# Filler PE transposes in the routing section between the output projection and the first expert block

A Trainium2 kernel in raw Bass, reviewed for correctness before it was run.

## The reference

~~~python
import math
import jax, jax.numpy as jnp
from jax import lax
import numpy as np
D_MODEL = 1024
BATCH = 1
SEQ = 512
DEPTH = 1
CHUNK = 64
MIX_WIDTH = D_MODEL
ATTN_WIDTH = MIX_WIDTH // 2
ATTN_HEAD_DIM = 64
ATTN_HEADS = ATTN_WIDTH // ATTN_HEAD_DIM
ATTN_KV_HEADS = max(1, ATTN_HEADS // 4)
ATTN_GROUP = ATTN_HEADS // ATTN_KV_HEADS
WINDOW = 128
WIN_CHUNKS = WINDOW // CHUNK
DN_WIDTH = MIX_WIDTH - ATTN_WIDTH
DN_HEAD_DIM = 128
DN_HEADS = DN_WIDTH // DN_HEAD_DIM
DN_CONV_WIDTH = 4
N_EXPERTS = 32
TOP_K = 4
D_FF = D_MODEL
SWIGLU_LIMIT = 7.0
SWIGLU_ALPHA = 1.702
MOE_BLOCK = 128
NORM_EPS = 1e-6
IN_SIZES = (ATTN_HEADS * ATTN_HEAD_DIM, ATTN_KV_HEADS * ATTN_HEAD_DIM, ATTN_KV_HEADS * ATTN_HEAD_DIM,
            DN_WIDTH, DN_WIDTH, DN_WIDTH, DN_WIDTH, DN_HEADS, DN_HEADS)
IN_WIDTH = sum(IN_SIZES)
IN_SPLITS = tuple(int(s) for s in np.cumsum(IN_SIZES)[:-1])
kernel_name = "hybrid_swa_sink_gdn_moe_block"
def rms_norm(x, w):
    xf = x.astype(jnp.float32)
    y = xf * lax.rsqrt(jnp.mean(xf * xf, axis=-1, keepdims=True) + NORM_EPS)
    return (y * w.astype(jnp.float32)).astype(x.dtype)
def l2_norm(x):
    return x * lax.rsqrt(jnp.sum(x * x, axis=-1, keepdims=True) + NORM_EPS)
def swa_sink_attention(q, k, v, sinks):
    Bsz, S = q.shape[0], q.shape[1]
    nc = S // CHUNK
    qc = q.reshape(Bsz, nc, CHUNK, ATTN_KV_HEADS, ATTN_GROUP, ATTN_HEAD_DIM)
    kc = k.reshape(Bsz, nc, CHUNK, ATTN_KV_HEADS, ATTN_HEAD_DIM)
    vc = v.reshape(Bsz, nc, CHUNK, ATTN_KV_HEADS, ATTN_HEAD_DIM)
    def band(t):
        parts = [jnp.pad(t, ((0, 0), (j, 0), (0, 0), (0, 0), (0, 0)))[:, :nc]
                 for j in range(WIN_CHUNKS - 1, -1, -1)]
        return jnp.concatenate(parts, axis=2)
    kb, vb = band(kc), band(vc)
    shift = jnp.repeat(jnp.arange(WIN_CHUNKS - 1, -1, -1), CHUNK)
    valid = jnp.arange(nc)[:, None] >= shift[None, :]
    s = jnp.einsum('bnqhgd,bnkhd->bnhgqk', qc, kb).astype(jnp.float32) * (ATTN_HEAD_DIM ** -0.5)
    s = jnp.where(valid[None, :, None, None, None, :], s, -jnp.inf)
    sink = jnp.broadcast_to(
        sinks.astype(jnp.float32).reshape(ATTN_KV_HEADS, ATTN_GROUP)[None, None, :, :, None, None],
        s.shape[:-1] + (1,))
    p = jax.nn.softmax(jnp.concatenate([s, sink], axis=-1), axis=-1)[..., :-1]
    o = jnp.einsum('bnhgqk,bnkhd->bnqhgd', p.astype(v.dtype), vb)
    return o.reshape(Bsz, S, ATTN_HEADS * ATTN_HEAD_DIM)
def causal_depthwise_conv(x, w):
    return lax.conv_general_dilated(
        x, w[:, None, :].astype(x.dtype), window_strides=(1,),
        padding=[(DN_CONV_WIDTH - 1, 0)], dimension_numbers=('NWC', 'WIO', 'NWC'),
        feature_group_count=x.shape[-1])
def chunked_gated_delta_rule(q, k, v, g, beta):
    Bsz, S, H, Dk = q.shape
    Dv = v.shape[-1]
    nc = S // CHUNK
    def chunks(t):
        return jnp.moveaxis(t.reshape((Bsz, nc, CHUNK, H) + t.shape[3:]), 3, 1)
    q = chunks(q) * (Dk ** -0.5)
    k = chunks(k)
    v = chunks(v)
    beta = chunks(beta)
    g = jnp.cumsum(chunks(g), axis=-1)
    tri = jnp.tril(jnp.ones((CHUNK, CHUNK), dtype=bool))
    tri_strict = jnp.tril(jnp.ones((CHUNK, CHUNK), dtype=bool), -1)
    decay = jnp.exp(jnp.where(tri, g[..., :, None] - g[..., None, :], -jnp.inf))
    k_beta = k * beta[..., None]
    lower = jnp.where(tri_strict, jnp.einsum('bhncd,bhnsd->bhncs', k_beta, k) * decay, 0.0)
    eye = jnp.eye(CHUNK, dtype=jnp.float32)
    rhs = jnp.concatenate([v * beta[..., None], k_beta * jnp.exp(g)[..., None]], axis=-1)
    sol = lax.linalg.triangular_solve(lower + eye, rhs, left_side=True, lower=True,
                                      unit_diagonal=True)
    u, w = sol[..., :Dv], sol[..., Dv:]
    intra = jnp.where(tri, jnp.einsum('bhncd,bhnsd->bhncs', q, k) * decay, 0.0)
    q_decayed = q * jnp.exp(g)[..., None]
    g_last = g[..., -1]
    k_to_end = k * jnp.exp(g_last[..., None] - g)[..., None]
    def step(state, xs):
        q_c, k_c, u_c, w_c, intra_c, gl_c = xs
        v_new = u_c - jnp.einsum('bhck,bhkv->bhcv', w_c, state)
        o_c = (jnp.einsum('bhck,bhkv->bhcv', q_c, state)
               + jnp.einsum('bhcs,bhsv->bhcv', intra_c, v_new))
        state = state * jnp.exp(gl_c)[..., None, None] + jnp.einsum('bhck,bhcv->bhkv', k_c, v_new)
        return state, o_c
    xs = tuple(jnp.moveaxis(t, 2, 0) for t in (q_decayed, k_to_end, u, w, intra, g_last))
    state0 = jnp.zeros((Bsz, H, Dk, Dv), jnp.float32)
    _, o = lax.scan(step, state0, xs)
    return jnp.transpose(o, (1, 0, 3, 2, 4)).reshape(Bsz, S, H, Dv)
def gated_deltanet(dq, dk, dv, dz, db, da, conv_w, a_log, dt_bias, out_norm_w):
    Bsz, S = dq.shape[0], dq.shape[1]
    qkv = jax.nn.silu(causal_depthwise_conv(jnp.concatenate([dq, dk, dv], axis=-1), conv_w))
    q, k, v = jnp.split(qkv.astype(jnp.float32), 3, axis=-1)
    hs = (Bsz, S, DN_HEADS, DN_HEAD_DIM)
    q = l2_norm(q.reshape(hs))
    k = l2_norm(k.reshape(hs))
    v = v.reshape(hs)
    beta = jax.nn.sigmoid(db.astype(jnp.float32))
    g = -jnp.exp(a_log.astype(jnp.float32)) * jax.nn.softplus(
        da.astype(jnp.float32) + dt_bias.astype(jnp.float32))
    o = chunked_gated_delta_rule(q, k, v, g, beta)
    o = rms_norm(o, out_norm_w) * jax.nn.silu(dz.astype(jnp.float32).reshape(hs))
    return o.reshape(Bsz, S, DN_WIDTH).astype(dq.dtype)
def clamped_swiglu_expert(xb, w_gu, b_gu, w_down, b_down):
    gu = xb @ w_gu + b_gu
    gate = jnp.minimum(gu[:, :D_FF], SWIGLU_LIMIT)
    up = jnp.clip(gu[:, D_FF:], -SWIGLU_LIMIT, SWIGLU_LIMIT)
    act = (up + 1.0) * (gate * jax.nn.sigmoid(gate * SWIGLU_ALPHA))
    return act @ w_down + b_down
def moe_ffn(h, router_w, router_b, w_gu, b_gu, w_down, b_down):
    Bsz, S, D = h.shape
    T = Bsz * S
    P = T * TOP_K
    ht = h.reshape(T, D)
    logits = (ht @ router_w).astype(jnp.float32) + router_b.astype(jnp.float32)
    top_val, top_idx = lax.top_k(logits, TOP_K)
    gates = jax.nn.softmax(top_val, axis=-1)
    pair_expert = top_idx.reshape(P).astype(jnp.int32)
    pair_token = jnp.arange(P, dtype=jnp.int32) // TOP_K
    pair_gate = gates.reshape(P)
    order = jnp.argsort(pair_expert)
    sorted_expert = pair_expert[order]
    counts = jnp.bincount(pair_expert, length=N_EXPERTS)
    padded = (counts + MOE_BLOCK - 1) // MOE_BLOCK * MOE_BLOCK
    start = jnp.cumsum(counts) - counts
    pstart = jnp.cumsum(padded) - padded
    dest = pstart[sorted_expert] + jnp.arange(P, dtype=jnp.int32) - start[sorted_expert]
    n_rows = P + N_EXPERTS * MOE_BLOCK
    n_blocks = n_rows // MOE_BLOCK
    row_token = jnp.zeros((n_rows,), jnp.int32).at[dest].set(pair_token[order])
    row_gate = jnp.zeros((n_rows,), jnp.float32).at[dest].set(pair_gate[order])
    block_expert = jnp.minimum(
        jnp.searchsorted(jnp.cumsum(padded), jnp.arange(n_blocks) * MOE_BLOCK, side='right'),
        N_EXPERTS - 1).astype(jnp.int32)
    xb = ht[row_token].reshape(n_blocks, MOE_BLOCK, D)
    def run_block(args):
        xb_i, e = args
        return clamped_swiglu_expert(xb_i, w_gu[e], b_gu[e], w_down[e], b_down[e])
    yb = lax.map(run_block, (xb, block_expert)).reshape(n_rows, D)
    y = jnp.zeros((T, D), jnp.float32).at[row_token].add(yb.astype(jnp.float32) * row_gate[:, None])
    return y.reshape(Bsz, S, D).astype(h.dtype)
def setup_inputs(seed: int = 0) -> dict:
    key = jax.random.key(seed)
    ks = jax.random.split(key, 18)
    f32 = jnp.float32
    L = DEPTH
    nrm = lambda k, s: jax.random.normal(k, s, f32)
    x = nrm(ks[0], (BATCH, SEQ, D_MODEL))
    norm_mix_w = 1.0 + 0.02 * nrm(ks[1], (L, D_MODEL))
    w_in = nrm(ks[2], (L, D_MODEL, IN_WIDTH)) * D_MODEL ** -0.5
    attn_q_norm_w = 1.0 + 0.02 * nrm(ks[3], (L, ATTN_HEAD_DIM))
    attn_k_norm_w = 1.0 + 0.02 * nrm(ks[4], (L, ATTN_HEAD_DIM))
    attn_sinks = 0.5 * nrm(ks[5], (L, ATTN_HEADS))
    dn_conv_w = nrm(ks[6], (L, DN_CONV_WIDTH, 3 * DN_WIDTH)) * DN_CONV_WIDTH ** -0.5
    dn_a_log = jnp.log(jax.random.uniform(ks[7], (L, DN_HEADS), f32, 1.0, 16.0))
    dt = jnp.exp(jax.random.uniform(ks[8], (L, DN_HEADS), f32, math.log(1e-3), math.log(1e-1)))
    dn_dt_bias = dt + jnp.log(-jnp.expm1(-dt))
    dn_out_norm_w = 1.0 + 0.02 * nrm(ks[9], (L, DN_HEAD_DIM))
    w_out = nrm(ks[10], (L, MIX_WIDTH, D_MODEL)) * MIX_WIDTH ** -0.5
    norm_ffn_w = 1.0 + 0.02 * nrm(ks[11], (L, D_MODEL))
    router_w = nrm(ks[12], (L, D_MODEL, N_EXPERTS)) * D_MODEL ** -0.5
    router_b = 0.01 * nrm(ks[13], (L, N_EXPERTS))
    expert_w_gate_up = nrm(ks[14], (L, N_EXPERTS, D_MODEL, 2 * D_FF)) * D_MODEL ** -0.5
    expert_b_gate_up = 0.01 * nrm(ks[15], (L, N_EXPERTS, 2 * D_FF))
    expert_w_down = nrm(ks[16], (L, N_EXPERTS, D_FF, D_MODEL)) * D_FF ** -0.5
    expert_b_down = 0.01 * nrm(ks[17], (L, N_EXPERTS, D_MODEL))
    return {"x": x, "norm_mix_w": norm_mix_w, "w_in": w_in, "attn_q_norm_w": attn_q_norm_w,
            "attn_k_norm_w": attn_k_norm_w, "attn_sinks": attn_sinks, "dn_conv_w": dn_conv_w,
            "dn_a_log": dn_a_log, "dn_dt_bias": dn_dt_bias, "dn_out_norm_w": dn_out_norm_w,
            "w_out": w_out, "norm_ffn_w": norm_ffn_w, "router_w": router_w, "router_b": router_b,
            "expert_w_gate_up": expert_w_gate_up, "expert_b_gate_up": expert_b_gate_up,
            "expert_w_down": expert_w_down, "expert_b_down": expert_b_down}
def reference(x, norm_mix_w, w_in, attn_q_norm_w, attn_k_norm_w, attn_sinks, dn_conv_w,
              dn_a_log, dn_dt_bias, dn_out_norm_w, w_out, norm_ffn_w, router_w, router_b,
              expert_w_gate_up, expert_b_gate_up, expert_w_down, expert_b_down):
    Bsz, S, _ = x.shape
    h = x
    for l in range(DEPTH):
        u = rms_norm(h, norm_mix_w[l])
        proj = u @ w_in[l]
        aq, ak, av, dq, dk, dv, dz, db, da = jnp.split(proj, IN_SPLITS, axis=-1)
        aq = rms_norm(aq.reshape(Bsz, S, ATTN_HEADS, ATTN_HEAD_DIM), attn_q_norm_w[l])
        ak = rms_norm(ak.reshape(Bsz, S, ATTN_KV_HEADS, ATTN_HEAD_DIM), attn_k_norm_w[l])
        av = av.reshape(Bsz, S, ATTN_KV_HEADS, ATTN_HEAD_DIM)
        attn_out = swa_sink_attention(aq, ak, av, attn_sinks[l])
        dn_out = gated_deltanet(dq, dk, dv, dz, db, da, dn_conv_w[l], dn_a_log[l],
                                dn_dt_bias[l], dn_out_norm_w[l])
        h = h + jnp.concatenate([attn_out, dn_out], axis=-1) @ w_out[l]
        h = h + moe_ffn(rms_norm(h, norm_ffn_w[l]), router_w[l], router_b[l],
                        expert_w_gate_up[l], expert_b_gate_up[l],
                        expert_w_down[l], expert_b_down[l])
    return h
_drawn_inputs = setup_inputs
def setup_inputs(seed=0):
    import zlib
    import numpy as np
    out = dict(_drawn_inputs(seed))
    spreads = {}
    factors = {'attn_q_norm_w': 5.147,
     'attn_k_norm_w': 6.252,
     'attn_sinks': 8.0,
     'expert_b_gate_up': 8.0,
     'expert_b_down': 8.0,
     'dn_out_norm_w': 2.697,
     'router_b': 3.101}
    for name, (base, spread) in spreads.items():
        noise = np.random.default_rng([zlib.crc32(name.encode()), seed]).standard_normal(out[name].shape)
        drawn = base * np.exp(spread * noise) if base else spread * noise
        out[name] = __import__('jax').numpy.asarray(drawn.astype(out[name].dtype))
    for name, factor in factors.items():
        out[name] = (out[name] * factor).astype(out[name].dtype)
    return out
~~~

## The kernel before

This version passed the check below.

Parts that the change does not touch are left out, as marked.

~~~python
from contextlib import ExitStack
import numpy as np
import concourse.bass as bass
from concourse import mybir
from concourse.alu_op_type import AluOpType as ALU
ACT = mybir.ActivationFunctionType
AX = mybir.AxisListType
F32 = mybir.dt.float32
I32 = mybir.dt.int32
U32 = mybir.dt.uint32
P = 128
D = 1024
S = 512
NT = S // P
KD = D // P
HA, DH, KV = 8, 64, 2
HP = HA // KV
CH = 64
NCH = S // CH
HD = 4
NE, TOPK = 32, 4
EPS = 1e-6
BT = 32
MAXB = S * TOPK // BT + NE
QW = 256
ROWS = S * 4
PAD_ROW = ROWS
NC = QW // 32
LIMIT, ALPHA = 7.0, 1.702
SLABS = [(0, 256), (256, 256), (512, 256), (2304, 260), (2564, 260)] + [(768 + 256 * i, 256) for i in range(6)]
SLABW = 260
NSL = 3
TOKU = 5 * NT
CHU = 12
LEVELS = [2, 4, 8, 16, 32, 64]
def hybrid_block(nc, x, norm_mix_w, w_in, qn_w, kn_w, sinks, conv_w, a_log, dt_bias, out_norm_w, w_out,
                 norm_ffn_w, router_w, router_b, w_gu, b_gu, w_dn, b_dn, out):
    ctx = ExitStack()
    with ctx:
        def sb(name, cols, dt=F32):
            return ctx.enter_context(nc.sbuf_tensor(name, [P, cols], dt))
        sems = {}
        def S_(name):
            if name not in sems:
                sems[name] = ctx.enter_context(nc.semaphore(name))
            return sems[name]
        acc_d = out.rearrange("t (j n) -> (t j) n", j=4)
        hn_d = nc.dram_tensor("hn_scratch", (ROWS, QW), F32).ap()
        WE = [sb("W0", 24576), sb("W1", 24576)]
        W0, W1 = WE
        GUW = [w[:, 0:16384].rearrange("p (k n) -> p k n", k=KD) for w in WE]
        DNW = [w[:, 16384:24576].rearrange("p (k n) -> p k n", k=KD) for w in WE]
        ident = sb("ident", P)
        XG = sb("XG", QW)
        XT = sb("XT", 2 * P)
        GU = sb("GU", 2 * QW)
        SIG = sb("SIG", QW)
        AT = sb("AT", 2 * P)
        Y = sb("Y", QW)
        BGU = [sb("BGU0", 2 * QW), sb("BGU1", 2 * QW)]
        BDN = [sb("BDN0", QW), sb("BDN1", QW)]
        IDX = sb("IDX", MAXB + 1, U32)
        IDXC = sb("IDXC", 2, U32)
        IDXS = sb("IDXS", 1, U32)
        LASTB = sb("LASTB", NE + 1, I32)
        GATE = sb("GATE", 4 * TOPK)
        SM = sb("SM", 416)
        def small(at, n):
            return SM[:, at:at + n]
        SSX, RSX = small(0, 4), small(4, 4)
        SSA, RNA = small(8, 40), small(48, 40)
        MXS, MNEG, ESK, DEN, RDEN = [small(88 + 4 * i, 4) for i in range(5)]
        SKT = small(108, 4)
        KWT = small(112, 64)
        AL, DTB = small(176, 4), small(180, 4)
        GV, SPT, SPM = small(184, 16), small(200, 16), small(216, 16)
        BETA = small(232, 16)
        GC, GLC = small(248, 16), small(264, 16)
        NGC = small(200, 16)
        EG, EGD, EGL = small(280, 16), small(296, 16), small(312, 16)
        SSQ, RSQ = small(328, 32), small(360, 32)
        SSO, RSO = small(392, 16), small(392, 16)
        SSH, RSH = small(408, 4), small(412, 4)
        FWT = small(112, KD)
        X = W0[:, 0:4096].rearrange("p (t n) -> p t n", t=NT)
        CV = [W0[:, 512 * i:512 * i + 512] for i in range(2)]
        SG = [W0[:, 1024 + 512 * i:1536 + 512 * i] for i in range(2)]
        ST = [W0[:, 2048 + 512 * i:2560 + 512 * i] for i in range(2)]
        SGZ = [W0[:, 3072:3584], W0[:, 3584:4096]]
        UT = W0[:, 4096:8192].rearrange("p (k n) -> p k n", k=KD)
        SL = [W0[:, 8192 + i * KD * SLABW:8192 + (i + 1) * KD * SLABW].rearrange("p (k n) -> p k n", k=KD) for i in range(NSL)]
        AQ = W0[:, 14432:17504].rearrange("p (t n) -> p t n", t=NT)
        QNT = W0[:, 17504:19552].rearrange("p (c h q) -> p c h q", c=NCH, h=HP)
        KNT = W0[:, 19552:20064]
        AVS = W0[:, 20064:20448].rearrange("p (i n) -> p i n", i=3)
        MSK = [W0[:, 20480 + P * i:20608 + P * i] for i in range(7)]
        TRIU = W0[:, 21376:21504]
        ONES = W0[:, 21504:21632]
        NEGM = W0[:, 21632:21760]
        STATE = W0[:, 21760:22272]
        WO1 = W0[:, 16384:20480].rearrange("p (k n) -> p k n", k=4)
        QTM, KTM, VTM = [W1[:, 2048 * i:2048 * i + 2048].rearrange("p (t h n) -> p t h n", t=NT, h=HD)
                         for i in range(3)]
        OB = W1[:, 4096:6144].rearrange("p (t n) -> p t n", t=NT)
        WO0 = W1[:, 0:4096].rearrange("p (k n) -> p k n", k=4)
        DZ = W1[:, 6144:8224].rearrange("p (t n) -> p t n", t=NT)
        CAT = W1[:, 20480:24576].rearrange("p (k n) -> p k n", k=KD)
# ... lines 108 to 114 left out
        B = [{n: slot(i, c) for i, n in enumerate(names)} for c in range(NT)]
        for b in B:
            b.update(INT=b["KH"], CT=b["KB"], P1=b["QN"], USOL=b["QE"], U=b["KHT"], T=b["KBT"], WT=b["QNT"], VN=b["DEC"])
        STATES = [STATE, B[0]["T"]]
        QNB = [W1[:, 8224 + 640 * i:8864 + 640 * i] for i in range(2)]
        PB = [W1[:, 9504 + 512 * i:10016 + 512 * i] for i in range(2)]
        PT = W1[:, 10528:11040]
        SQA = W1[:, 11040:11680]
        NW = W1[:, 11680:12704]
        CWR = W1[0:48, 12704:12832]
        CW = W0[:, 23808:23856]
        ZNW = W0[:, 23856:23984]
        SQD = SGZ
        HNT = [W1[:, 4096 + D * i:4096 + D * i + D].rearrange("p (k n) -> p k n", k=KD) for i in range(2)]
        HN = [W1[:, 6144 + D * i:6144 + D * i + D] for i in range(2)]
        H = [W1[:, at:at + D] for at in (9216, 10240, 11264, 8192)]
        FW = W0[:, 22272:23296]
        RW = W0[:, 23296:23552].rearrange("p (k n) -> p k n", k=KD)
        RB = W0[:, 23552:23584]
        LG = W0[:, 23584:23712].rearrange("p (t n) -> p t n", t=NT)
        MX8 = W0[:, 23712:23744].rearrange("p (t n) -> p t n", t=NT)
        MI8 = W0[:, 23744:23776].bitcast(U32).rearrange("p (t n) -> p t n", t=NT)
        MIF = W0[:, 23776:23808].rearrange("p (t n) -> p t n", t=NT)
        RT = W0[:, 20480:22272]
        OH = RT[:, 0:512].rearrange("p (t k e) -> p t k e", t=NT, k=TOPK)
        MASK = RT[:, 512:640].rearrange("p (t e) -> p t e", t=NT)
        IO32 = RT[:, 640:672]
        IOB = RT[:, 800:800 + MAXB + 1]
        ONE32 = RT[:, 900:932]
        STRU = RT[:, 932:1060]
        ONER = RT[:, 1060:1188]
        TOKM = RT[:, 1188:1192]
        PJ, PM4 = RT[:, 1192:1193], RT[:, 1193:1194]
        PJI, PMI = RT[:, 1194:1195].bitcast(I32), RT[:, 1195:1196].bitcast(I32)
        LPAD = RT[:, 1428:1428 + MAXB + 1]
        RK, TPOS, BLK = [RT[:, 1196 + 16 * i:1212 + 16 * i] for i in range(3)]
        RKI = RT[:, 1276:1292].bitcast(I32)
        NBF, BEF, BSF = [RT[:, 1292 + 32 * i:1324 + 32 * i] for i in range(3)]
        NBI = RT[:, 1388:1420].bitcast(I32)
        GSUM, GREC = RT[:, 1420:1424], RT[:, 1424:1428]
        MSUM = RT[:, 1556:1620].rearrange("p (t e) -> p t e", t=2)
        BASE = RT[:, 1620:1748].rearrange("p (t e) -> p t e", t=NT)
        LISTS = W1[:, 20480:24576]
        OHB = LISTS[:, 0:512].rearrange("p (t k e) -> p t k e", t=NT, k=TOPK)
# ... lines 159 to 161 left out
        GATEB = ident[:, 0:MAXB + 1]
        XGV = XG[:, :].rearrange("p (f c) -> p c f", c=NC)
        XTV = XT[:, :].rearrange("p (c f) -> p c f", c=NC)
        ACTV = GU[:, 0:QW].rearrange("p (f c) -> p c f", c=NC)
        ATV = AT[:, :].rearrange("p (c f) -> p c f", c=NC)
        PS = [ctx.enter_context(nc.psum_tensor(f"PS{i}", [P, 512], F32))[:, :] for i in range(4)]
        PSC = ctx.enter_context(nc.psum_tensor("PSC", [P, 2, 512], F32))
        PS += [PSC[:, 0, :], PSC[:, 1, :]]
        PS += [ctx.enter_context(nc.psum_tensor(f"PS{i}", [P, 512], F32))[:, :] for i in (6, 7)]
        PA = PS[0:2]
        TA, TB, AO, XP = PS[2], PS[3], PS[6], PS[7]
        RANKS = PS[6][:, 0:NT * NE].rearrange("p (t e) -> p t e", t=NT)
        COUNT = PS[7][:, 0:NE]
        LISTP, GATEP = PS[3][:, 0:MAXB + 1], PS[2][:, 0:MAXB + 1]
        LGP = [PS[5][:, 0:NE], PS[4][:, 0:NE]]
        GPS, DPS, RPS = PS[0], PS[1][:, 0:QW], PS[6][:, 0:P]
# ... lines 178 to 193 left out
        NORM_AT = {6: (0,), 7: (1,), 8: (2,), 9: (3, 4), 10: (5, 6, 7)}
        EARLY = 11
# ... lines 196 to 295 left out
        def _(g):
            g.memset(XG[:, :], 0.0).then_inc(S_("xg_zeroed"), 1)
            g.memset(ident[:, :], 0.0).then_inc(S_("p_a"), 1)
            g.memset(ONES, 1.0).then_inc(S_("ones"), 1)
            for b in BGU + BDN:
# ... lines 301 to 303 left out
            g.wait_ge(S_("p_a"), 3)
            g.affine_select(out=ident[:, :], in_=ident[:, :], compare_op=ALU.not_equal, fill=1.0, base=0,
                            pattern=[[-1, P]], channel_multiplier=1).then_inc(S_("ident"), 1)
            g.affine_select(out=TRIU, in_=TRIU, compare_op=ALU.is_ge, fill=0.0, base=0,
                            pattern=[[1, P]], channel_multiplier=-1).then_inc(S_("tri"), 1)
            g.affine_select(out=NEGM, in_=NEGM, compare_op=ALU.is_ge, fill=-1e30, base=0,
                            pattern=[[1, P]], channel_multiplier=-1).then_inc(S_("tri"), 1)
            for i, s in enumerate([1] + LEVELS):
# ... lines 312 to 315 left out
                g.wait_ge(S_("p_b"), 4 * i + 2)
                g.affine_select(out=odd, in_=odd, compare_op=ALU.is_ge, fill=0.0, base=0,
                                pattern=[[-2 * s, P // (2 * s)], [0, s]], channel_multiplier=1).then_inc(S_("p_b"), 1)
                g.wait_ge(S_("p_b"), 4 * i + 3)
                g.affine_select(out=odd, in_=odd, compare_op=ALU.is_ge, fill=0.0, base=s - 1,
                                pattern=[[2 * s, P // (2 * s)], [0, s]], channel_multiplier=-1).then_inc(S_("p_b"), 1)
            g.wait_ge(S_("att_out"), NCH)
# ... lines 323 to 353 left out
            g.wait_ge(S_("consts"), 7)
            g.affine_select(out=STRU, in_=STRU, compare_op=ALU.is_gt, fill=0.0, base=0,
                            pattern=[[1, P]], channel_multiplier=-1).then_inc(S_("consts"), 1)
            g.wait_ge(S_("mask"), 2)
# ... lines 358 to 598 left out
        def _(pe):
            def mm(o, l, r, st, sp_):
                return pe.matmul(o, l, r, start=st, stop=sp_)
            pe.wait_ge(S_("ident"), 1)
            def u_transposes(t):
                pe.wait_ge(S_("u_ready"), t + 1)
                for half in range(2):
# ... lines 606 to 608 left out
                    for j in range(4):
                        k = 4 * half + j
                        last = pe.transpose(PS[2 + half][:, j * P:(j + 1) * P], X[:, t, k * P:(k + 1) * P], ident[:, :])
                    last.then_inc(S_("ut_ps"), 1)
            def bank_free(n):
# ... lines 614 to 620 left out
            def tok_unit(n):
# ... lines 622 to 631 left out
                if t == NT - 1:
                    pe.transpose(TB[:, 0:P], ident[:, :], ident[:, :]).then_inc(S_("slab_used"), 1)
            u_transposes(0)
            for n in range(TOKU):
# ... lines 636 to 646 left out
            pe.wait_ge(S_("par_in"), 16 * 8)
            pe.transpose(XP[:, 0:48], CWR, ident[0:48, 0:48]).then_inc(S_("cw_ps"), 1)
            conv_unit(0)
            def qk_transposes(t):
# ... lines 651 to 654 left out
                for h in range(4):
                    pe.transpose(TA[:, h * P:(h + 1) * P], q[:, h * P:(h + 1) * P], ident[:, :])
                pe.transpose(TB[:, 0:P], q[:, 512:640], ident[:, :]).then_inc(S_("qk_ps"), 1)
            qk_transposes(0)
            qk_transposes(1)
            pe.wait_ge(S_("kt_ready"), 2)
            pe.wait_ge(S_("avs_in"), 16 * 6)
            def headwise(bank, sem, l, r):
# ... lines 663 to 665 left out
                last.then_inc(S_(sem), 1)
            def dt(c, i, n, ready, count):
                m = 4 * c + i
                pe.wait_ge(S_(ready), count)
                if m >= 2:
                    pe.wait_ge(S_("dt_ready"), m - 1)
                for h in range(HD):
                    last = pe.transpose(PS[4 + m % 2][:, h * P:(h + 1) * P], B[c][n][:, h * P:(h + 1) * P], ident[:, :])
                last.then_inc(S_("dt_ps"), 1)
            def li(c):
# ... lines 676 to 692 left out
            for i in range(CHU + 2):
                if i < CHU:
                    if i:
                        conv_unit(i)
                    if i % 2:
                        pe.transpose(TB[:, 0:P], ident[:, :], ident[:, :]).then_inc(S_("slab_used"), 1)
                if 2 <= i < NCH + 2:
                    n = i - 2
# ... lines 701 to 730 left out
                if 1 <= i <= NCH:
# ... lines 732 to 738 left out
                    for g in range(4):
                        last = pe.transpose(TA[0:k, g * P:(g + 1) * P], PB[n % 2][:, g * P:g * P + k], ident[:, :])
                    last.then_inc(S_("pt_ps"), 1)
                if 2 <= i:
# ... lines 743 to 748 left out
                    for t in range(NT):
                        last = pe.transpose(XP[:, t * P:(t + 1) * P], ST[u % 2][:, t * P:(t + 1) * P], ident[:, :])
                    last.then_inc(S_("st_ps"), 1)
                if i == EARLY + 1:
                    pe.wait_ge(S_("att_out"), NCH)
                    prepare(0)
                if i == EARLY + 2:
                    prepare(1)
            for c in range(2, NT):
                prepare(c)
            li(NT - 1)
            def t0(c):
                pe.wait_ge(S_("u_init"), c + 1)
                if c >= 2:
                    pe.wait_ge(S_("t_ready"), c - 1)
                for h in range(HD):
                    hs = slice(h * P, (h + 1) * P)
                    last = pe.transpose(PS[c % 2][:, hs], B[c]["U"][:, hs], ident[:, :])
                last.then_inc(S_("t0_ps"), 1)
            t0(0)
            t0(1)
            pe.wait_ge(S_("dt_ready"), 4 * NT)
            pe.wait_ge(S_("dsub"), NT)
            STEPS = len(LEVELS) * NT
            def corners(lv):
                return [(b, b + 32, 32) for b in (0, 64)] if lv == 4 else [(0, 64, 64)]
            for m in range(STEPS + 1):
                if m < STEPS:
                    b, lv, bank = B[m % NT], m // NT, PS[4 + m % 2]
                    if m >= NT:
                        pe.wait_ge(S_("t_upd"), m - NT + 1)
                    else:
                        pe.wait_ge(S_("t_ready"), m + 1)
                    if lv < 4:
                        pe.wait_ge(S_("ct"), m + 1)
                        for h in range(HD):
                            last = mm(compact(bank, lv)[:, h], b["CT"][:, h * P:(h + 1) * P], even(b["T"], lv)[:, h], True, True)
                    else:
                        for h in range(HD):
                            for at, to, s in corners(lv):
                                last = pe.matmul(bank[to:to + s, h * s:h * s + s], b["LT"][at:at + s, h * P + to:h * P + to + s],
                                                 b["T"][at:at + s, h * P + at:h * P + at + s], start=True, stop=True,
                                                 tile_position=(at, to), skip_group_check=True)
                    last.then_inc(S_("p1_ps"), 1)
                if m >= 1:
                    n = m - 1
                    b, lv, bank = B[n % NT], n // NT, PS[6 - 6 * (n % 2)]
                    pe.wait_ge(S_("p1_ready"), n + 1)
                    if n >= NT:
                        pe.wait_ge(S_("u_upd"), n - NT + 1)
                    if n == 1:
                        pe.wait_ge(S_("t_ready"), 3)
                    if n >= 2:
                        if n - 2 < 5 * NT:
                            pe.wait_ge(S_("t_upd"), n - 1)
                        else:
                            pe.wait_ge(S_("u_upd"), n - 1)
                    if lv < 4:
                        for h in range(HD):
                            last = mm(bank[:, h * 64:h * 64 + 64], b["U"][:, h * P:(h + 1) * P], b["P1"][:, h * 64:h * 64 + 64], True, True)
                    elif lv == 4:
                        for h in range(HD):
                            for at, to, s in corners(lv):
                                last = pe.matmul(bank[to:to + s, h * s:h * s + s], b["U"][to:to + s, h * P + to:h * P + to + s],
                                                 b["P1"][to:to + s, h * s:h * s + s], start=True, stop=True,
                                                 tile_position=(to, to), skip_group_check=True)
                    else:
                        for h in range(HD):
                            last = pe.matmul(bank[0:64, h * 64:h * 64 + 64], b["P1"][64:P, h * 64:h * 64 + 64],
                                             b["U"][64:P, h * P + 64:h * P + P], start=True, stop=True,
                                             tile_position=(64, 0), skip_group_check=True)
                    last.then_inc(S_("p2_ps"), 1)
                if m < 2:
                    t0(m + 2)
            def uw(c):
                pe.wait_ge(S_("u_upd"), (len(LEVELS) - 1) * NT + c + 1)
                pe.wait_ge(S_("uw") if c else S_("li"), 2 * c if c else 2 * NT)
                pe.wait_ge(S_("vb_ready"), c + 1)
                headwise(PS[2], "uw_ps", B[c]["U"], B[c]["VB"])
                headwise(PS[3], "uw_ps", B[c]["KBEG"], B[c]["U"])
            def dcat(c):
                pe.wait_ge(S_("dn_out"), c + 1)
                if c >= 2:
                    pe.wait_ge(S_("dcat"), c - 1)
                for h in range(HD):
                    last = pe.transpose(PS[2 + c % 2][:, h * P:(h + 1) * P], OB[:, c, h * P:(h + 1) * P], ident[:, :])
                last.then_inc(S_("dcat_ps"), 1)
            early = [(half, k) for half in range(2) for k in range(4)]
            def early_outproj(count):
                for _ in range(count):
                    half, k = early.pop(0)
                    mm(PS[half], CAT[:, k, 0:P], WO0[:, k, half * 512:half * 512 + 512], k == 0, False)
            pe.wait_ge(S_("wo_in"), 16 * 3)
            uw(0)
            uw(1)
            pe.wait_ge(S_("u_upd"), len(LEVELS) * NT)
            for c in range(NT):
                b, state = B[c], STATES[c % 2]
                if c:
                    pe.wait_ge(S_("uw"), 2 * c + 2)
                    pe.wait_ge(S_("state"), c)
                    headwise(PS[7], "ws_ps", b["WT"], state)
                early_outproj(2 if c == 0 else 1)
                pe.wait_ge(S_("vnew"), c + 1)
                if c < NT - 1:
                    headwise(PS[5], "kv_ps", b["KTE"], b["VN"])
                if c >= 2:
                    pe.wait_ge(S_("o_evac"), c - 1)
                for h in range(HD):
                    hs = slice(h * P, (h + 1) * P)
                    o = PS[6 - 2 * (c % 2)][:, hs]
                    if c:
                        mm(o, b["QET"][:, hs], state[:, hs], True, False)
                    last = mm(o, b["INT"][:, hs], b["VN"][:, hs], c == 0, True)
                last.then_inc(S_("o_ps"), 1)
                if c + 2 < NT:
                    uw(c + 2)
            early_outproj(len(early))
            pe.wait_ge(S_("uw"), 2 * NT)
            dcat(0)
            def h_transposes(t):
                pe.wait_ge(S_("h_add"), 2 * t + 2)
                pe.wait_ge(S_("dcat"), NT)
                for half in range(2):
                    if t:
                        pe.wait_ge(S_("ht_ready"), 2 * t - 1 + half)
                    for j in range(4):
                        k = 4 * half + j
                        last = pe.transpose(PS[2 + half][:, j * P:(j + 1) * P], H[t][:, k * P:(k + 1) * P], ident[:, :])
                    last.then_inc(S_("ht_ps"), 1)
            def logits(t):
                pe.wait_ge(S_("ht_ready"), 2 * t + 2)
                if t >= 2:
                    pe.wait_ge(S_("logits"), t - 1)
                for k in range(KD):
                    last = mm(LGP[t % 2], HNT[t % 2][:, k, :], RW[:, k, :], k == 0, k == KD - 1)
                last.then_inc(S_("lg_ps"), 1)
            for n in range(2 * NT):
                t, half = n // 2, n % 2
                if half == 0:
                    pe.wait_ge(S_("dcat"), t + 1)
                if n >= 2:
                    pe.wait_ge(S_("h_add"), n - 1)
                for k in range(0 if t else 4, KD):
                    w = WO0[:, k, :] if k < 4 else WO1[:, k - 4, :]
                    last = mm(PS[n % 2], CAT[:, k, t * P:(t + 1) * P], w[:, half * 512:half * 512 + 512], k == 0, k == KD - 1)
                last.then_inc(S_("outproj"), 1)
                if n < NT - 1:
                    dcat(n + 1)
                if n in (3, 4, 6):
                    h_transposes(n // 2 - 1)
                if n == 4:
                    pe.wait_ge(S_("rw_scaled"), 1)
                    logits(0)
                if n == 5:
                    logits(1)
            logits(2)
            h_transposes(3)
            logits(3)
            pe.wait_ge(S_("consts"), 8)
            pe.wait_ge(S_("msum"), 2)
            mm(COUNT, ONER, MSUM[:, 1, :], True, False)
            mm(RANKS[:, 0, :], STRU, MASK[:, 0, :], True, True)
            mm(RANKS[:, 1, :], ONER, MASK[:, 0, :], True, False)
            mm(RANKS[:, 1, :], STRU, MASK[:, 1, :], False, True)
            mm(RANKS[:, 2, :], ONER, MSUM[:, 0, :], True, False)
            mm(RANKS[:, 2, :], STRU, MASK[:, 2, :], False, True)
            mm(RANKS[:, 3, :], ONER, MSUM[:, 1, :], True, False)
            pe.wait_ge(S_("mask"), NT)
            mm(COUNT, ONER, MASK[:, 3, :], False, True).then_inc(S_("count_ps"), 1)
            mm(RANKS[:, 3, :], STRU, MASK[:, 3, :], False, True).then_inc(S_("rank_ps"), 1)
            for t in range(NT):
                pe.wait_ge(S_("t1_ready"), t + 1)
                pe.wait_ge(S_("b1_ready"), t + 1)
                for k in range(TOPK):
                    last = mm(PS[4][0:MAXB + 1, 0:BT], B1[:, t, k, :], T1[:, t, k, :], t == 0 and k == 0, t == NT - 1 and k == TOPK - 1)
            last.then_inc(S_("list_ps"), 1)
            pe.transpose(RPS, ident[:, :], ident[:, :]).then_inc(S_("d_ps"), 1)
            pe.wait_ge(S_("rows4"), 1)
            pe.transpose(LISTP, L4, ident[0:MAXB + 1, 0:MAXB + 1]).then_inc(S_("list_t"), 1)
            pe.wait_ge(S_("tg_ready"), 1)
            for i in range(4 * TOPK):
                t, k = i // TOPK, i % TOPK
                last = mm(PS[5][0:MAXB + 1, 0:BT], B1[:, t, k, :], TG[:, t, k, :], i == 0, i == 4 * TOPK - 1)
            last.then_inc(S_("gate_ps"), 1)
            pe.wait_ge(S_("rows4"), 2)
            pe.transpose(GATEP, G4, ident[0:MAXB + 1, 0:MAXB + 1]).then_inc(S_("gl_ps"), 1)
            def gate_up(i, p, rnd, first_of_expert, first):
                pe.wait_ge(S_("xt_ready"), i + 1)
                if not first:
                    pe.wait_ge(S_("gu_evac"), i)
                for k in range(KD):
                    if first_of_expert and k % 2 == 0:
                        pe.wait_ge(S_(f"gu_in{p}{k // 2}"), rnd)
                    for j in range(4):
                        rhs = GUW[p][:, k, :].rearrange("p (g n) -> p g n", g=2)[:, :, j * QW:(j + 1) * QW]
                        last = pe.matmul(GPS[32 * j:32 * j + 32, :].rearrange("p (g n) -> p g n", g=2),
                                         XT[:, 32 * k:32 * k + 32], rhs,
                                         start=(k == 0), stop=(k == KD - 1), tile_position=(0, 32 * j), skip_group_check=True)
                    if k % 2:
                        last.then_inc(S_(f"gu_read{k // 2}" if k < KD - 1 else "gu_ps"), 1)
            def down(i, p, rnd):
                pe.wait_ge(S_("at_ready"), i + 1)
                pe.wait_ge(S_("y_ready"), i + 1)
                if rnd is not None:
                    pe.wait_ge(S_(f"dn_in{p}0"), rnd)
                    pe.wait_ge(S_(f"dn_in{p}1"), rnd)
                for k in range(KD):
                    for j in range(4):
                        last = pe.matmul(DPS[32 * j:32 * j + 32, :],
                                         AT[:, 32 * k:32 * k + 32],
                                         DNW[p][:, k, j * QW:(j + 1) * QW],
                                         start=(k == 0), stop=(k == KD - 1), tile_position=(0, 32 * j), skip_group_check=True)
                    if k == KD // 2 - 1:
                        last.then_inc(S_("dn_read"), 1)
                last.then_inc(S_("d_ps"), 1)
            def more_blocks(e, p, before, rnd):
                last = pe.value_load(LASTB[0:1, bass.ds(e, 1)], min_val=0, max_val=MAXB - 1)
                with pe.If(last > before + 1):
                    with pe.Fori(before + 2, last + 1) as i:
                        gate_up(i, p, rnd, False, False)
                        down(i - 1, p, rnd)
                return last
            def expert(e, p, before, rnd, prnd):
                gate_up(before + 1, p, rnd, True, False)
                down(before, 1 - p, prnd)
                return more_blocks(e, p, before, rnd)
            gate_up(0, 0, 16, True, True)
            last = pe.value_load(LASTB[0:1, 0:1], min_val=0, max_val=MAXB - 1)
            with pe.If(last > 0):
                gate_up(1, 0, 16, False, False)
                down(0, 0, 16)
            with pe.If(last > 1):
                with pe.Fori(2, last + 1) as i:
                    gate_up(i, 0, 16, False, False)
                    down(i - 1, 0, 16)
            with pe.Fori(0, NE // 2 - 1) as r:
                last = pe.value_load(LASTB[0:1, bass.ds(2 * r, 1)], min_val=0, max_val=MAXB - 1)
                last = expert(2 * r + 1, 1, last, (r + 1) * 16, (r + 1) * 16)
                expert(2 * r + 2, 0, last, (r + 2) * 16, (r + 1) * 16)
            last = pe.value_load(LASTB[0:1, NE - 2:NE - 1], min_val=0, max_val=MAXB - 1)
            last = expert(NE - 1, 1, last, NE * 8, NE * 8)
            down(last, 1, NE * 8)
        @block.vector
        def _(v):
            stt, tt, ts = v.scalar_tensor_tensor, v.tensor_tensor, v.tensor_scalar
            chain = [0]
            def link(ins):
                chain[0] += 1
                ins.then_inc(S_("v_chain"), 1)
                v.wait_ge(S_("v_chain"), chain[0])
            v.wait_ge(S_("nw_in"), 16)
            for t in range(NT):
                r = RSX[:, t:t + 1]
                v.wait_ge(S_("ssx"), t + 1)
                ts(SSX[:, t:t + 1], SSX[:, t:t + 1], 1.0 / D, EPS, ALU.mult, ALU.add).then_inc(S_("meansq"), 1)
                v.wait_ge(S_("sqrt"), t + 1)
                link(v.reciprocal(r, r))
                stt(out=X[:, t, :], in0=X[:, t, :], scalar=RSX[:, t:t + 1], in1=NW, op0=ALU.mult, op1=ALU.mult).then_inc(S_("u_ready"), 1)
            v.wait_ge(S_("par_in"), 16 * 8)
            link(stt(out=KWT, in0=KWT, scalar=DH ** -0.5, in1=SIG[:, 0:64], op0=ALU.mult, op1=ALU.mult))
            for t in range(NT):
                v.wait_ge(S_("tok_evac"), 2 * NT + t + 1)
                link(tt(SQA, AQ[:, t, 0:640], AQ[:, t, 0:640], ALU.mult))
                link(v.tensor_reduce(SSA[:, 10 * t:10 * t + 10], SQA.rearrange("p (h n) -> p h n", h=10), AX.X, ALU.add))
            ts(SSA, SSA, 1.0 / DH, EPS, ALU.mult, ALU.add).then_inc(S_("meansq"), 1)
            v.wait_ge(S_("sqrt"), NT + 1)
            link(v.reciprocal(RNA, RNA))
            def qk_normed(t):
                if t >= 2:
                    v.wait_ge(S_("qk_ps"), t - 1)
                q = QNB[t % 2]
                tt(q[:, 0:512].rearrange("p (h g d) -> p g h d", h=4, g=2),
                   AQ[:, t, 0:512].rearrange("p (g h d) -> p g h d", g=2, h=4),
                   RNA[:, 10 * t:10 * t + 8].rearrange("p (g h o) -> p g h o", g=2, o=1).to_broadcast([P, 2, 4, 64]), ALU.mult).then_inc(S_("qkn"), 1)
                k = q[:, 512:640].rearrange("p (g d) -> p g d", g=2)
                tt(k, AQ[:, t, 512:640].rearrange("p (g d) -> p g d", g=2), bc(RNA[:, 10 * t + 8:10 * t + 10], 64), ALU.mult).then_inc(S_("qkn"), 1)
                v.wait_ge(S_("qkn"), 3 * t + 2)
                tt(k, k, bm(KWT, 2), ALU.mult).then_inc(S_("qkn"), 1)
            qk_normed(0)
            qk_normed(1)
            for t in range(NT):
                v.wait_ge(S_("z_sig"), t + 1)
                tt(DZ[:, t, 0:512], DZ[:, t, 0:512], SGZ[t % 2], ALU.mult).then_inc(S_("z_done"), 1)
            v.wait_ge(S_("z_done"), NT)
            for t in range(NT):
                tt(h4(DZ[:, t, 0:512]), h4(DZ[:, t, 0:512]), bm(ZNW, HD), ALU.mult).then_inc(S_("zw"), 1)
            link(tt(SPT.rearrange("p (t h) -> p t h", t=NT), DZ[:, :, 516:520], bm(DTB, NT), ALU.add))
            link(ts(SPM, SPT, -1.0, None, ALU.mult))
            tt(SPM, SPM, SPT, ALU.min).then_inc(S_("dn_vec"), 1)
            v.wait_ge(S_("dn_vec"), 1)
            link(ts(SPT, SPT, 0.0, None, ALU.max))
            v.wait_ge(S_("dn_act"), 2)
            ts(SPM, SPM, 1.0, None, ALU.add).then_inc(S_("dn_vec"), 1)
            v.wait_ge(S_("dn_act"), 4)
            link(tt(SPT, SPT, SPM, ALU.add))
            v.wait_ge(S_("dn_act"), 3)
            link(ts(AL, AL, -1.0, None, ALU.mult))
            tt(GV.rearrange("p (t h) -> p t h", t=NT), SPT.rearrange("p (t h) -> p t h", t=NT), bm(AL, NT), ALU.mult).then_inc(S_("dn_vec"), 1)
            v.wait_ge(S_("cw_ps"), 1)
            v.tensor_copy(CW, XP[:, 0:48]).then_inc(S_("cw_evac"), 1)
            v.wait_ge(S_("cw_evac"), 1)
            qk_normed(2)
            qk_normed(3)
            def taps(i):
                n = TOKU + i
                v.wait_ge(S_("proj_ps"), n + 1)
                if i >= 2:
                    v.wait_ge(S_("sig"), i - 1)
                    v.wait_ge(S_("silu"), i - 1)
                src, cv = PA[n % 2], CV[i % 2]
                ts(cv, src, CW[:, 36 + i:37 + i], None, ALU.mult).then_inc(S_("conv"), 1)
                for j in range(1, 4):
                    v.wait_ge(S_("conv"), 4 * i + j)
                    col = (3 - j) * 12 + i
                    stt(out=cv[:, j:S], in0=src[:, 0:S - j], scalar=CW[:, col:col + 1], in1=cv[:, j:S],
                        op0=ALU.mult, op1=ALU.add).then_inc(S_("conv"), 1)
            def silu(i):
                v.wait_ge(S_("sig"), i + 1)
                if i >= 2:
                    v.wait_ge(S_("st_ps"), i - 1)
                tt(ST[i % 2], CV[i % 2], SG[i % 2], ALU.mult).then_inc(S_("silu"), 1)
            def softmax_a(n):
                w = P if n else CH
                v.wait_ge(S_("sc_ps"), n + 1)
                if n >= 2:
                    v.wait_ge(S_("pt_ps"), n - 1)
                if n:
                    v.wait_ge(S_("shifted"), n)
                sc = PSC[:, :, 0:256].rearrange("p k (h n) -> p k h n", h=2)[:, :, :, 0:w]
                link(v.tensor_reduce(MXS.rearrange("p (k h) -> p k h", k=2), sc, AX.X, ALU.max))
                link(tt(MXS, MXS, SKT, ALU.max))
                link(tt(MNEG, SKT, MXS, ALU.subtract))
                pb = PB[n % 2].rearrange("p (k h n) -> p k h n", k=2, h=2)[:, :, :, 0:w]
                tt(pb, sc, MXS.rearrange("p (k h o) -> p k h o", k=2, o=1).to_broadcast([P, 2, 2, w]), ALU.subtract).then_inc(S_("shifted"), 1)
            def softmax_b(n):
# ... lines 1085 to 1100 left out
            def decayed(c):
# ... lines 1102 to 1109 left out
                link(tt(h4(b["CT"]), h4(b["LT"]), bm(MSK[0], HD), ALU.mult))
                tt(h4(b["U"]), bm(ident[:, :], HD), h4(b["CT"]), ALU.subtract).then_inc(S_("u_init"), 1)
            for i in range(CHU + 1):
                if i < CHU:
# ... lines 1114 to 1340 left out
_INS = ["x", "norm_mix_w", "w_in", "attn_q_norm_w", "attn_k_norm_w", "attn_sinks", "dn_conv_w", "dn_a_log", "dn_dt_bias",
        "dn_out_norm_w", "w_out", "norm_ffn_w", "router_w", "router_b", "expert_w_gate_up", "expert_b_gate_up",
        "expert_w_down", "expert_b_down"]
def kernel(**inputs):
# ... lines 1345 to 1350 left out
    for name in _INS:
        a = _np.ascontiguousarray(inputs[name])[0]
        arrays[f"in_{name}"] = a
        args.append(nc.dram_tensor(f"in_{name}", a.shape, _mybir.dt.from_np(a.dtype), kind="ExternalInput").ap())
    out = nc.dram_tensor("out_0", (S, D), _mybir.dt.float32, kind="ExternalOutput").ap()
# ... lines 1356 to 1359 left out
~~~

## The change

The routing section leaves the tensor engine waiting several times on vector and scalar work, just before the expert matmuls begin. The change fills these gaps with transposes of the identity so that the array stays active and its clock does not drop. Forty of them, in groups of 4, 6, 16 and 14, write to a PSUM bank that is idle between the last output-projection evacuation and the first down projection. They carry no semaphore and nothing uses their result.

~~~diff
--- before.py
+++ after.py
@@ -901,11 +901,16 @@
                     pe.wait_ge(S_("rw_scaled"), 1)
                     logits(0)
                 if n == 5:
                     logits(1)
+            def fill(count):
+                for _ in range(count):
+                    pe.transpose(PS[1][:, 0:P], ident[:, :], ident[:, :])
             logits(2)
             h_transposes(3)
+            fill(4)
             logits(3)
+            fill(6)
             pe.wait_ge(S_("consts"), 8)
             pe.wait_ge(S_("msum"), 2)
             mm(COUNT, ONER, MSUM[:, 1, :], True, False)
             mm(RANKS[:, 0, :], STRU, MASK[:, 0, :], True, True)
@@ -916,8 +921,9 @@
             mm(RANKS[:, 3, :], ONER, MSUM[:, 1, :], True, False)
             pe.wait_ge(S_("mask"), NT)
             mm(COUNT, ONER, MASK[:, 3, :], False, True).then_inc(S_("count_ps"), 1)
             mm(RANKS[:, 3, :], STRU, MASK[:, 3, :], False, True).then_inc(S_("rank_ps"), 1)
+            fill(16)
             for t in range(NT):
                 pe.wait_ge(S_("t1_ready"), t + 1)
                 pe.wait_ge(S_("b1_ready"), t + 1)
                 for k in range(TOPK):
@@ -930,8 +936,9 @@
             for i in range(4 * TOPK):
                 t, k = i // TOPK, i % TOPK
                 last = mm(PS[5][0:MAXB + 1, 0:BT], B1[:, t, k, :], TG[:, t, k, :], i == 0, i == 4 * TOPK - 1)
             last.then_inc(S_("gate_ps"), 1)
+            fill(14)
             pe.wait_ge(S_("rows4"), 2)
             pe.transpose(GATEP, G4, ident[0:MAXB + 1, 0:MAXB + 1]).then_inc(S_("gl_ps"), 1)
             def gate_up(i, p, rnd, first_of_expert, first):
                 pe.wait_ge(S_("xt_ready"), i + 1)
~~~

## The check

The check is the build for the chip, then a run in the instruction-level simulator with its race detector on. The run must end, and the outputs must be finite and agree with the reference within bounds. The ways it can end:

A. it passes
B. a data race: two accesses to the same memory (SBUF, PSUM or DRAM) that nothing orders, a PSUM bank conflict among them
C. a semaphore race: a wait that different increments can meet, or an increment or clear that is not ordered with a wait and can change what the wait sees
D. deadlock or hang: instructions wait on each other for ever, whether the build finds the cycle, the simulator stops, or the run times out
E. NaN or inf turns up in an output or on the way
F. wrong values: finite, but they differ from the reference by more than the check allows
G. a read of memory that was never written or still holds another tile's data, or an access out of bounds
H. the build refuses the kernel: no space, an operand or instruction that the hardware rules do not allow, or a check of the builder such as low-precision accumulation
I. the chip stops the program with an error

## The review, before the run

The change adds one helper, `pe.transpose(PS[1][:, 0:P], ident[:, :], ident[:, :])`, called 4 + 6 + 16 + 14 = 40 times. It adds a PSUM write target (bank `PS[1]`) and extra reads of `ident`. Each needs ordering on both sides.

**PS[1] before the fills.** The last earlier writers are the output projections with odd n, the final one being n = 7. Their reader signals `h_add`, as `pe.wait_ge(S_("h_add"), n - 1)` shows: that wait lets the bank of n - 2 be overwritten. `h_transposes(3)` begins with `pe.wait_ge(S_("h_add"), 2 * t + 2)`, that is 8, so all eight evacuations are finished. The first `fill(4)` comes after that call on the same queue. Had it been placed one line higher, before `h_transposes(3)`, nothing would have ordered it against the read of n = 7.

**PS[1] during the fills.** The PE's other targets here are:
- logits: PS[5] and PS[4]
- `COUNT`: PS[7]
- `RANKS` and `RPS`: PS[6]
- the list and gate matmuls: PS[4] and PS[5]
- `LISTP` and `GATEP`: PS[3] and PS[2]
- H transposes: PS[2] and PS[3]

Each bank is its own [P, 512] fp32 tensor, so evacuations running beside a fill touch other banks. No bank conflict appears in the visible code.

**PS[1] after the fills.** `DPS` is `PS[1][:, 0:QW]`. Its next PE writer is `down(0, ...)`, later on the same queue and opening with `start=(k == 0)`. Bits left set by the fills therefore do not matter.

This is the least trusted place. `d_ps` is seeded to 1 by the `RPS` transpose, before `fill(14)`, and `down(0)` needs `y_ready >= 1`. The omitted consumer loop therefore probably runs a dummy Y evacuation on its first trip. If it read `DPS` on `d_ps >= 1` alone, it would race with `fill(14)`.

Two orderings probably close this. In the natural pipeline, Y of block i-1 follows the activation of block i, which waits for `gu_ps`; gate_up(0) is issued after every fill. If the read instead takes its gate from `GATEB`, that data depends on `gl_ps`, also after the fills. If the dummy read occurs, it sees an identity in 128 columns and old projection values in the rest, all finite. The omitted loop prevents full proof.

**ident.** `GATEB = ident[:, 0:MAXB + 1]` overwrites 97 columns with gates. The gates come from `GATEP`, whose producer increments `gl_ps`. `fill(14)` stands before that transpose and no fill follows it. The Trainium skill's PSUM page says matmuls start and complete in program order, so `gl_ps` covers the fills' reads. A fill after that line would have raced.

**Repeated unsynchronised PE writes to one place.** The passing version already does this with identity transposes into `TB[:, 0:P]` for `slab_used`. These PE writes, all from full 128-row transposes, are in order.

**Accumulation groups.** PS[1] closed its last group with `k == KD - 1` at n = 7. Rank, count, list and gate groups lie in other banks. A fill clears bits only in its own bank, by the same page's zero-region rule. `fill(16)` falls after both the COUNT and RANKS groups are closed, and `fill(14)` after the gate group.

**Semaphores and deadlock.** Fills neither wait nor increment; all counts are unchanged. `d_ps`, `gl_ps`, `rank_ps` and `gate_ps` keep their increments and order. Fills only delay later work by a bounded amount.

**Operands.** fp32 [128,128] into fp32 [128,128] is the form of the existing `RPS` transpose. `ident` is complete after `pe.wait_ge(S_("ident"), 1)`. `fill` is local and defined before use.

**Numerics.** No visible result depends on fill output. Whether transposes keep the clock up is doubtful, since the skill's TensorE page says transpose mode does not count as busy in the same way; that affects speed only.

Chances: A 90%, B 5%, C 1%, D 1%, E 0.5%, F 1%, G 0.5%, H 0.8%, I 0.2%.

Forecast: A.

## The result

The version passed the check. It also gave the right result on a Trainium2 chip.

## An earlier try

An earlier version of this change failed with a data race:

~~~text
PsumBankConflict: PSUM bank conflict (core 0): DVE READ(PS1) and the earlier PE WRITE(PS1) both use PSUM bank 1, partitions 0-31, and nothing orders them: the earlier instruction is PE instruction #1017 and engine DVE is only synchronized with PE instructions through #1006. Two engines may not access one 2048-byte PSUM bank within the same 32-partition quadrant at the same time, reads included and whether or not their bytes overlap (here partitions 0-127 on PE and 0-127 on DVE): the bank is one single-ported RAM per partition and the hardware does not arbitrate. On trn2 the NEFF runs to completion and NRT reports TRAINIUM_NC_ERROR_TYPE_PSUM_COLLISION (NRT_EXEC_COMPLETED_WITH_ERR, code 1004), a colliding read can return corrupted data and a colliding Activation or DVE write is mostly dropped; measured for every pairing of a PE write, an Activation read or write and a DVE read or write in one block, clean across quadrants and across banks. Order the two with a semaphore wait, or put them on different banks. (neuron-cc's scheduler fences such pairs, in a pass concourse does not run; Tile serializes the accesses to each PSUM bank.)
[cut]
~~~

From that version to this one:

~~~diff
--- before.py
+++ after.py
@@ -900,19 +900,18 @@
                 if n == 4:
                     pe.wait_ge(S_("rw_scaled"), 1)
                     logits(0)
                 if n == 5:
                     logits(1)
             def fill(count):
                 for _ in range(count):
                     pe.transpose(PS[1][:, 0:P], ident[:, :], ident[:, :])
             logits(2)
-            fill(3)
             h_transposes(3)
             fill(4)
             logits(3)
             fill(6)
             pe.wait_ge(S_("consts"), 8)
             pe.wait_ge(S_("msum"), 2)
             mm(COUNT, ONER, MSUM[:, 1, :], True, False)
             mm(RANKS[:, 0, :], STRU, MASK[:, 0, :], True, True)
             mm(RANKS[:, 1, :], ONER, MASK[:, 0, :], True, False)
~~~

## Which parts matter

Each of these was run through the same check:

- the change without its part at lines 920 to 920 (from `for t in range(NT):`) of the kernel before: passed the check
- the change without its part at lines 934 to 934 (from `pe.wait_ge(S_("rows4"), 2)`) of the kernel before: passed the check

## Why

All forty fills write bank `PS[1]` and read `ident`. Three places decide whether that is safe.

**Front edge: the last reader of PS[1].** In the output projection, `PS[n % 2]` puts n = 7 into `PS[1]`. Its evacuation is the last one signalled on `h_add`. While issuing n = 7, the PE has waited only for `h_add` 6 (`n - 1`), and `h_transposes(2)`, issued at n = 6, waited for the same value.

`logits(2)` waits on `ht_ready` 6 and `logits` 1, and neither concerns n = 7. The first wait that does is in `h_transposes(3)`: `pe.wait_ge(S_("h_add"), 2 * t + 2)`, that is 8. `fill(4)` stands after that call on the same queue.

The earlier try settles this place. It had `fill(3)` between `logits(2)` and `h_transposes(3)`, and the check reported `DVE READ(PS1) and the earlier PE WRITE(PS1)`. Removing that one line is the whole shown difference, and the version then passes.

The tool's numbers agree, if each matmul and each transpose counts as one instruction and waits do not count. `logits(2)` then counts as its eight matmuls. If #1006 is the last matmul of n = 7, which carries `outproj`, `logits(2)` is #1007 to #1014 and #1017 is the last transpose of `fill(3)`. The DVE had waited for the projection, but nothing made the PE wait for the DVE.

**Back edge: the next use of PS[1].** The next visible PE writer is `down(0, ...)` through `DPS`, later on the same queue and starting with `start=(k == 0)`. It therefore inherits neither data nor written-bits from the fills.

The doubtful point is `d_ps`: the `RPS` transpose raises it before `fill(14)`. A consumer that read `DPS` on that count alone would meet the fills. Its code is left out. The race detector found no conflict with `fill(14)` present, so in the simulated run something ordered any such access. Which wait does so is not shown.

**ident.** `GATEB` overlays the first 97 columns of `ident` (MAXB is 96). The transpose into `GATEP` carries `gl_ps`, and every fill is issued before it. PE work completes in order, so a writer of `GATEB` that waits for `gl_ps` also waits for the fills' reads. The writer is left out. A fill after that transpose would have lost this order (not run).

**Accumulation.** The open groups during this section use `PS[4]` to `PS[7]`, so any clearing of written-bits by a fill stays in `PS[1]` and touches none of them. Each of them is also closed before the next fill is issued, so no group is open at the four places; a fill into the bank of an open group would be the dangerous slip (not run).

**Semaphores.** The fills neither wait nor increment, so every count is as in the version that passed before.

The two runs with a part left out, without `fill(16)` and without `fill(14)`, both passed. They show that neither group is needed for correctness, as expected of writes nobody uses. Leaving out `fill(4)` or `fill(6)` was not run. No timing is shown, so the gain is unsettled.

## On a chip

This version also gave the right result on a Trainium2 chip, so correctness there is shown for that run. What stays open is whether the fills help speed: no timing is shown, and the Trainium skill's page "TensorE: Matmul & The Clock Gate" says transpose mode does not count as PE activity in the same way.

## The review in hindsight

The forecast was right. The step that decided it was tying the first fill to `h_transposes(3)` and its wait for `h_add` 8. The review then said of the slot one line higher that "nothing would have ordered it against the read of n = 7". That slot is where the earlier try had `fill(3)`, and it failed as a race on exactly that bank.

The review gave least trust to the early `d_ps` increment before `fill(14)`. The pass shows no conflict there, but neither of the two orderings it offered is confirmed, because the consumer lines are left out.

One statement was inaccurate without consequence: "Each bank is its own [P, 512] fp32 tensor". `PS[4]` and `PS[5]` are the two halves of one tensor, `PSC`, of shape `[P, 2, 512]`. Each half is still 512 fp32 values per partition, one 2 KiB bank, so the argument about separate banks stands.

## What to carry to other kernels

Work whose result nobody uses still occupies a PSUM bank. For filler writes, find the last access, read or write, that each other engine makes to the bank and the exact wait on the issuing queue that covers it, then place the filler after that wait. A wait by the reader on the writer gives no order for the next write; here one line of placement separated a bank conflict from a pass. Check the other end as well: the next use of the bank, and any later overwrite of the filler's input.
